# A change to a kernel

A Trainium2 kernel in raw Bass. Each change is traced through the code before it is run; then its result is given, and at the end why.

## The inputs

From the reference program:

~~~python
D_MODEL = 1024
BATCH = 1
SEQ = 256
DEPTH = 2
GRID_W = 64
CTX_LEN = 256
EPS = 1e-6
N_MOD = 6
SSD_HEADS = 16
SSD_HEAD_DIM = 64
SSD_INNER = SSD_HEADS * SSD_HEAD_DIM
SSD_GROUPS = 4
SSD_STATE = 128
SSD_CONV = 5
SSD_CHUNK = 128
SSD_BC = SSD_GROUPS * SSD_STATE
SSD_CONV_DIM = SSD_INNER + 2 * SSD_BC
SSD_STATE_COLS = SSD_CONV_DIM + 2 * SSD_HEADS
CF_CH = 1024
CF_KERNEL = 31
AB_IN = SSD_INNER + SSD_STATE_COLS + 2 * CF_CH
AB_OUT = SSD_INNER + CF_CH
HG_HEADS = 8
HG_DK = 128
HG_DV = D_MODEL // HG_HEADS
HG_KEY = HG_HEADS * HG_DK
HG_VAL = HG_HEADS * HG_DV
HG_CHUNK = 64
HG_IN = HG_KEY + 2 * HG_VAL + 2 * HG_KEY
N_EXPERTS = 16
N_EXPERT_GROUPS = 4
EXPERTS_PER_GROUP = N_EXPERTS // N_EXPERT_GROUPS
TOP_K = 2
D_EXPERT = 512
N_EVEN = (DEPTH + 1) // 2
N_ODD = DEPTH // 2
ROPE_THETA = 10000.0
NORM_EPS = 1e-6
NEG_INF = -1e30
TINY = 1e-30
D_FF = 2816
Q_BLOCK = 128
MLA_HEADS = 8
MLA_NOPE = 64
MLA_ROPE = 32
MLA_V = 64
MLA_Q_LORA = 256
MLA_KV_LORA = 128
GLA_HEADS = 4
def setup_inputs(seed=0):
    out = dict(first_inputs(seed))
    for name, value in second_inputs(seed + 1).items():
        if name != "x":
            out[name + "_2"] = value
    return out
def setup_inputs(seed=0):
    import zlib
    import numpy as np
    out = dict(_drawn_inputs(seed))
    spreads = {}
    factors = {'hg_lb': 4.181,
     'ffn_norm_2': 3.403,
     'mix_norm_2': 3.073,
     'mla_q_norm_2': 8.0,
     'mla_kv_norm_2': 8.0,
     'gla_b_a_2': 3.239,
     'gla_out_norm_2': 7.05,
     'nsa_pos_k_2': 8.0,
     'final_norm_2': 8.039,
     'nsa_pos_v_2': 8.0}
    for name, (base, spread) in spreads.items():
        noise = np.random.default_rng([zlib.crc32(name.encode()), seed]).standard_normal(out[name].shape)
        drawn = base * np.exp(spread * noise) if base else spread * noise
        out[name] = jnp.asarray(drawn.astype(out[name].dtype))
    for name, factor in factors.items():
        out[name] = (out[name] * factor).astype(out[name].dtype)
    return out
~~~

## The kernel

This version passes the check below. Parts that the changes do not touch are left out, as marked.

~~~python
from contextlib import ExitStack, contextmanager
import numpy as np
import concourse.bass as bass
from concourse import mybir
F32 = mybir.dt.float32
F32R = mybir.dt.float32r
U32 = mybir.dt.uint32
ALU = mybir.AluOpType
ACT = mybir.ActivationFunctionType
AX = mybir.AxisListType
P = 128
D = 1024
KD = D // P
SEQ = 256
TT = 2 * SEQ
NT = TT // P
# ... lines 17 to 26 left out
    VCOL[_name] = _n
    _n += _w
NV = _n
# ... lines 30 to 36 stand in the diff
    RCOL[_name] = _n
    _n += _w
NROUTE = _n
# ... lines 40 to 48 left out
class Ring:
    def __init__(self, nc, ctx):
        self.buf, self.landed, self.queue, self.sent, self.used, self.free_at = {}, {}, {}, {}, {}, {}
        for a, n in (("A", 4096), ("B", 4096), ("C", 2048), ("D", 2048)):
            self.buf[a] = ctx.enter_context(nc.sbuf_tensor(f"weights_{a}", [P, n], F32))
# ... lines 54 to 57 left out
    def load(self, sp, area, after, sem=None):
# ... lines 59 to 68 left out
def stage(nc, names):
    handles = {name: nc.alloc_semaphore(name=f"{name}_{nc.next_id()}") for name in names.split()}
    with nc.Block() as block:
        yield block, handles
    nc.clear_and_free_semaphores(list(handles.values()))
    nc.all_engine_barrier()
def chain(eng, sem, base=0):
    n = [0]
    def link(ins):
        n[0] += 1
        ins.then_inc(sem, 1)
        eng.wait_ge(sem, base + n[0])
        return n[0]
    return link
class Program:
    def __init__(self, nc, ctx, d, out):
        self.nc, self.ctx, self.d, self.out = nc, ctx, d, out
        sb = self.sb
        self.ring = Ring(nc, ctx)
        self.open_residual()
        self.H = sb(ctx, "normed", [P, KD, TT])
# ... lines 90 to 93 left out
        self.ps = ctx.enter_context(nc.psum_tensor("ps", [P, 8, 512], F32))
# ... lines 95 to 99 left out
    def sb(self, ctx, name, shape, dt=F32, side=None):
        return ctx.enter_context(self.nc.sbuf_tensor(f"{name}_{self.nc.next_id()}", shape, dt, side=side))
    def open_residual(self):
        self.residual = ExitStack()
        self.X = self.sb(self.residual, "residual", [P, KD, TT], F32, "right")
# ... lines 105 to 108 left out
    def c(self, name, n=P, p=P, off=0):
        c = CCOL[name] + off
        return self.cst[0:p, c:c + n]
# ... lines 112 to 153 left out
        nc, ring, ps, mod, d, cond = self.nc, self.ring, self.ps, self.mod, self.d, self.cond
# ... lines 155 to 228 left out
    def credit(self, engine, sem, column=1):
# ... lines 230 to 235 left out
    def rms_norm(self, src, dst, chunks, tokens, scale, shift=None, permuted=False, eps=None):
        nc, ps = self.nc, self.ps
        halves = [(c, slice(c * SEQ, (c + 1) * SEQ)) for c in range(tokens // SEQ)]
        with ExitStack() as ctx:
# ... lines 240 to 242 left out
            with stage(nc, "squared summed rooted inverted scaled shifted") as (block, s):
                @block.scalar
                def _(act):
# ... lines 246 to 250 left out
                    nc.scalar.activation(root[:], ps[:, 0, 0:tokens], ACT.Sqrt, bias=self.eps[:, 0:1],
                                         scale=1.0 / (chunks * P)).then_inc(s["rooted"], 1)
                    if shift is not None:
                        for k in range(chunks):
                            act.wait_ge(s["scaled"], (k + 1) * len(halves))
                            for c, t in halves:
                                nc.scalar.activation(dst(k, t), dst(k, t), ACT.Identity,
                                                     bias=shift(k, c)).then_inc(s["shifted"], 1)
                @block.tensor
                def _(pe):
                    for k in range(chunks):
                        pe.wait_ge(s["squared"], k + 1)
                        nc.tensor.matmul(ps[:, 0, 0:tokens], self.c("ones"), sq[:, k % 2, :],
                                         start=(k == 0), stop=(k == chunks - 1)).then_inc(s["summed"], 1)
# ... lines 265 to 293 left out
    def out_projection(self, panels, kchunks, rhs, layer, tokens, permuted=False, scale=None):
        nc, ring, ps, X = self.nc, self.ring, self.ps, self.X
        per = 4096 // kchunks // P
        SLOTS, AHEAD, PK = 4, 3, 8
        parts = kchunks // PK
        pieces = KD * parts
# ... lines 300 to 329 left out
                def _(sp):
                    for i, area in enumerate(panels):
                        ring.load(sp, area, per * parts * (i + 1), s["lo_done"])
# ... lines 333 to 385 left out
    def even_in(self, Z, XBC, U, dt_tok, LA):
        nc, ring, ps, H = self.nc, self.ring, self.ps, self.H
# ... lines 388 to 390 left out
        GATED, STATE = 16, 32
# ... lines 392 to 489 left out
                def _(sp):
                    sp.dma_start(wdt[:].rearrange("p k n -> p (k n)"), self.d["w_dt"]).then_inc(s["wdt_in"], 16)
                    sp.dma_start(drow[:], self.d["ssd_rows"].partition_broadcast(P)).then_inc(s["rows_in"], 16)
                    for i, area in enumerate(areas):
                        for h in range(4):
                            ring.load(sp, "CD"[h % 2], 4 * i + h + 1, s["m_used"])
                        ring.load(sp, area, 8 * (i + 1), s["lo_done"])
# ... lines 497 to 553 left out
                def _(pool):
                    nc.gpsimd.memset(U[:], 0.0).then_inc(s["u_zeroed"], 1)
                    nc.gpsimd.memset(XBC[:], 0.0).then_inc(s["x_zeroed"], 1)
# ... lines 557 to 649 left out
        nc, ps, H = self.nc, self.ps, self.H
# ... lines 651 to 656 left out
                def _(sp):
                    sp.dma_start(self.X[:].rearrange("p k t -> p (k t)"), self.d["x"]).then_inc(s["x_in"], 16)
                    sp.wait_ge(s["x_in"], 16)
# ... lines 660 to 696 left out
        nc, ps = self.nc, self.ps
# ... lines 698 to 700 left out
        orders = [[2, 3, 0, 1], [3, 2, 1, 0]]
        steps = [(d, t) for d in range(2) for t in orders[d]]
# ... lines 703 to 715 left out
                            last = nc.tensor.transpose(ps[:, i % 4, t * P:(t + 1) * P], xbc(i, t), self.c("ident"))
# ... lines 717 to 911 left out
                def _(dve):
                    for k in range(KD):
                        nc.vector.tensor_tensor(Z[:, k, :], Z[:, k, :], Y[:, k, :], ALU.mult).then_inc(s["gated"], 1)
# ... lines 915 to 930 left out
        nc, H = self.nc, self.H
        with stage(nc, "hi_done lo_done") as (block, s):
            @block.scalar
            def _(act):
                for k in range(KD):
                    nc.scalar.activation(hi[:, k, :], H[:, k, 0:tokens], ACT.Copy).then_inc(s["hi_done"], 1)
            @block.vector
            def _(dve):
                for k in range(KD):
                    dve.wait_ge(s["hi_done"], k + 1)
                    nc.vector.tensor_tensor(lo[:, k, :], H[:, k, 0:tokens], hi[:, k, :].bitcast(F32), ALU.subtract).then_inc(s["lo_done"], 1)
# ... lines 942 to 947 left out
        nc, ring, ps, X, H, d = self.nc, self.ring, self.ps, self.X, self.H, self.d
# ... lines 949 to 956 left out
        order, at = [], {}
# ... lines 958 to 1014 left out
            hid = self.sb(ctx, "hidden", [P, 512])
# ... lines 1016 to 1143 left out
                            last = nc.tensor.transpose(ps[:, HB, c * P:(c + 1) * P], hid[:, c * P:(c + 1) * P], self.c("ident"))
# ... lines 1145 to 1390 left out
        nc, ring, ps, X, H, d = self.nc, self.ring, self.ps, self.X, self.H, self.d
# ... lines 1392 to 1408 left out
        order, at = [], {}
# ... lines 1410 to 1461 left out
            hid = self.sb(ctx, "hidden", [P, 512])
# ... lines 1463 to 1601 left out
                            last = nc.tensor.transpose(ps[:, HB, c * P:(c + 1) * P], hid[:, c * P:(c + 1) * P], self.c("ident"))
# ... lines 1603 to 1804 left out
        nc, ring, ps, H = self.nc, self.ring, self.ps, self.H
# ... lines 1806 to 1821 left out
                def _(sp):
                    sp.dma_start(rows[:].rearrange("p l n -> p (l n)"), self.d["lb_rows"].partition_broadcast(P)).then_inc(s["rows_in"], 16)
                    for i, area in enumerate(areas):
                        ring.load(sp, area, KD * (i + 1), s["lo_done"])
# ... lines 1826 to 1926 left out
            def _(act):
                for t in range(NT):
                    nc.scalar.activation(LF[:, t, :], K[:, t, :], ACT.Ln).then_inc(s["ln_done"], 1)
            @block.vector
            def _(dve):
                for t in range(NT):
                    dve.wait_ge(s["ln_done"], t + 1)
                    nc.vector.tensor_scalar(K[:, t, :], K[:, t, :], -1.0, 1.0, ALU.mult, ALU.add).then_inc(s["k_done"], 1)
    def recurrence(self, units, lf, kt, kall, q, v, v2, mids, out, context):
        nc, ps, H = self.nc, self.ps, self.H
# ... lines 1937 to 1978 left out
                            last = nc.tensor.transpose(ps[:, KT, t * P:(t + 1) * P], kt(u, t), self.c("ident"))
# ... lines 1980 to 2113 left out
        nc, ps = self.nc, self.ps
# ... lines 2115 to 2127 left out
                def _(pe):
                    for j in range(pairs):
                        pe.wait_ge(s["squared"], j + 1)
                        nc.tensor.matmul(ps[:, j, :], self.c("ones"), sq[:, j, :, :].rearrange("p h t -> p (h t)"),
                                         start=True, stop=True).then_inc(s["summed"], 1)
# ... lines 2133 to 2164 left out
        nc, ps, X, R = self.nc, self.ps, self.X, self.R
# ... lines 2166 to 2172 left out
                def _(sp):
                    sp.dma_start(grow[:], self.d["final_rows"][0].partition_broadcast(P)).then_inc(s["gain_in"], 16)
# ... lines 2175 to 2194 left out
                    nc.vector.tensor_tensor(rstd[:], ssq[:, :, 0], ssq[:, :, 1], ALU.add).then_inc(s["summed"], 1)
# ... lines 2196 to 2205 left out
        nc, ps, R, H = self.nc, self.ps, self.R, self.H
# ... lines 2207 to 2237 left out
                        nc.vector.tensor_scalar(diag[:, t, :], self.c("ident"), rstd[:, t:t + 1], None, ALU.mult).then_inc(s["diag_made"], 1)
# ... lines 2239 to 2241 left out
    def row_projection(self, panels, rhs):
        nc, ring, ps, R = self.nc, self.ring, self.ps, self.R
        SLOTS, LEAD = 6, 5
# ... lines 2245 to 2254 left out
                def _(sp):
                    for i, area in enumerate(panels):
                        ring.load(sp, area, 4 * (i + 1), s["lo_done"])
# ... lines 2258 to 2304 left out
    def feed_forward(self, n):
        nc, ring, ps, R = self.nc, self.ring, self.ps, self.R
        BLOCKS, SLOTS, LEAD = 11, 6, 5
        used = {a: ring.used[a] for a in "ABCD"}
        order, at = [], {}
# ... lines 2310 to 2323 left out
        with ExitStack() as ctx:
# ... lines 2325 to 2329 left out
            hid = self.sb(ctx, "hidden", [P, 2, 256])
# ... lines 2331 to 2336 left out
            with stage(nc, "x_turned xh_done xl_done squared rooted inverted hi_done lo_done used silu_done hid_done hid_turned "
                           "hh_done hl_done added") as (block, s):
                @block.sync
                def _(sp):
                    for m, (kind, b, j) in enumerate(order):
                        if j == (3 if kind == "GU" else 1):
                            ring.load(sp, area_of(kind, b), m + 1, s["lo_done"])
# ... lines 2344 to 2347 left out
                            last = nc.tensor.transpose(ps[:, k, t * P:(t + 1) * P], R[:, t, k * P:(k + 1) * P], self.c("ident"))
# ... lines 2349 to 2432 left out
                def _(dve):
                    V = nc.vector
                    def lo(m):
# ... lines 2436 to 2443 left out
                    def hidden(b):
# ... lines 2445 to 2489 left out
                def _(sp):
                    sp.dma_start(pos[:], self.d["positions"].partition_broadcast(P)).then_inc(s["pos_in"], 16)
# ... lines 2492 to 2509 left out
                def _(act):
                    act.wait_ge(s["link"], 2 + 7 + 8)
                    nc.scalar.activation(sin, sin, ACT.Sin).then_inc(s["sines"], 1)
                    nc.scalar.activation(cos, cos, ACT.Sin).then_inc(s["sines"], 1)
    def rotate(self, jobs, cos, sin, swap):
        nc, ps = self.nc, self.ps
        with ExitStack() as ctx:
            part = self.sb(ctx, "rotated", [P, 2, 2, SEQ])
            with stage(nc, "swapped sin_done cos_done done") as (block, s):
                def wide(t, n):
                    return t.unsqueeze(1).to_broadcast([P, n, SEQ])
# ... lines 2521 to 2530 left out
                def _(dve):
                    for i, x in enumerate(jobs):
# ... lines 2533 to 2536 left out
                        nc.vector.tensor_tensor(part[:, i % 2, 0:n, :], ps[:, i % 2, 0:n * SEQ].rearrange("p (n t) -> p n t", n=n),
                                                wide(sin, n), ALU.mult).then_inc(s["sin_done"], 1)
# ... lines 2539 to 2541 left out
                @block.gpsimd
                def _(pool):
                    for i, x in enumerate(jobs):
# ... lines 2545 to 2703 stand in the diff
    def hybrid_mixer(self):
        nc, ring, ps, H = self.nc, self.ring, self.ps, self.H
        base = ring.chunks
        GAC = 3
        with ExitStack() as ctx:
# ... lines 2709 to 2711 left out
            GK = self.sb(ctx, "gla_k", [P, 2, SEQ])
# ... lines 2713 to 2724 left out
                def _(sp):
                    for dst, name in ((uq[:].rearrange("p k n -> p (k n)"), "w_uq"), (uk[:], "w_uk"), (uv[:], "w_uv"), (a2[:], "w_a2")):
                        sp.dma_start(dst, self.d[name]).then_inc(s["loaded"], 16)
                    sp.dma_start(ba[:], self.d["gla_ba"].partition_broadcast(P)).then_inc(s["loaded"], 16)
                    for i, area in enumerate(areas):
                        ring.load(sp, area, base + (4 * (i + 1) if i < 3 else 14))
# ... lines 2731 to 2781 left out
                            V.tensor_scalar(GQ[:, 2 * m + half, :], ps[:, m, 0:SEQ], self.c("half", 1, off=half), 0.125,
                                            ALU.mult, ALU.mult).then_inc(s["dve_read"], 1)
# ... lines 2784 to 2800 left out
            with ExitStack() as gla:
                spec = dict(units=[(h, 0) for h in range(4)], lf=lambda u, t: LA[:, t, (u // 2) * P:(u // 2 + 1) * P],
                            kt=lambda u, t: GK[:, t, (u // 2) * P:(u // 2 + 1) * P],
# ... lines 2804 to 2812 left out
            Q = self.sb(ctx, "mla_q", [P, 8, SEQ])
            K = self.sb(ctx, "mla_k", [P, 8, SEQ])
            V_ = self.sb(ctx, "mla_v", [P, 2, 512])
# ... lines 2816 to 2818 left out
            with stage(nc, "products act_read dve_read kr_done") as (block, s):
# ... lines 2820 to 2836 left out
                def _(act):
                    for h in range(8):
                        act.wait_ge(s["products"], 2 * h + 1)
                        nc.scalar.activation(Q[:, h, :], ps[:, 2 * (h % 2), 0:SEQ], ACT.Copy).then_inc(s["act_read"], 1)
                @block.vector
                def _(dve):
                    nc.vector.tensor_scalar(KR[:, 0, :], C[:, GAC, :], self.c("rot_rows", 1), None, ALU.mult).then_inc(s["kr_done"], 1)
                    for h in range(8):
                        dve.wait_ge(s["products"], 2 * h + 2)
                        nc.vector.tensor_copy(K[:, h, :], ps[:, 2 * (h % 2) + 1, 0:SEQ]).then_inc(s["dve_read"], 1)
                    for t in range(2):
                        dve.wait_ge(s["products"], 17 + t)
                        nc.vector.tensor_copy(V_[:, t, :], ps[:, 4 + t, :]).then_inc(s["dve_read"], 1)
            self.rope_tables(cos[:], sin[:], 0)
            self.rotate([Q[:, 2 * j:2 * j + 2, :] for j in range(4)] + [KR[:]], cos[:], sin[:], self.c("swap_mla"))
            with stage(nc, "added") as (block, s):
# ... lines 2853 to 2861 stand in the diff
        base = ring.chunks
# ... lines 2863 to 2869 stand in the diff
            VC = self.sb(ctx, "value_cmp", [P, 4, 64])
            GT = self.sb(ctx, "branch_gates", [P, 2, 48])
            cos = self.sb(ctx, "cos", [P, SEQ])
# ... lines 2873 to 2879 stand in the diff
                CM = self.sb(inner, "cmp_masked", [P, 2, 4, SEQ])
                with stage(nc, "w_in act_read dve_read g_sum g_done") as (block, s):
                    def dve_count(j):
# ... lines 2883 to 2917 left out
                    def _(act):
                        for n in range(8):
                            act.wait_ge(ring.chunk_done, base + n + 1)
                            nc.scalar.activation(QR[:, n, :], ps[:, n % 6, 0:SEQ], ACT.Copy).then_inc(s["act_read"], 1)
                        act.wait_ge(s["g_sum"], 1)
                        nc.scalar.activation(GT[:].rearrange("p t n -> p (t n)"), ps[:, 6, 0:96], ACT.Sigmoid).then_inc(s["g_done"], 1)
                    @block.vector
                    def _(dve):
                        for n in range(8, 16):
# ... lines 2927 to 2930 left out
                            else:
                                kv, pair = divmod(n - 12, 2)
                                for half in range(2):
                                    nc.vector.tensor_scalar(CM[:, kv, 2 * pair + half, :], ps[:, n % 6, 0:SEQ],
                                                            self.c("half", 1, off=half), None, ALU.mult).then_inc(s["dve_read"], 1)
# ... lines 2936 to 2939 left out
                self.rotate([QR[:, 2 * j:2 * j + 2, :] for j in range(4)] + [K[:, 2 * j:2 * j + 2, :] for j in range(2)],
                            cos[:], sin[:], self.c("swap_nsa"))
                FL = self.sb(inner, "windows", [P, 2, 4, NC, 32])
# ... lines 2943 to 2949 stand in the diff
                        nc.vector.memset(VC[:], 0.0).then_inc(s["vc_zero"], 1)
                        for kv in range(2):
                            pe_ = self.v(("pos_k", "pos_v")[kv], 0, 32)
# ... lines 2953 to 2957 left out
                                    nc.vector.scalar_tensor_tensor(out=o, in0=pos, scalar=self.c("half", 1, off=g % 2),
                                                                   in1=x[:, part_:part_ + NC, :], op0=ALU.mult,
                                                                   op1=ALU.add).then_inc(s["windows"], 1)
                        dve.wait_ge(s["k_sum"], 1)
                        nc.vector.tensor_copy(kraw[:], ps[:, 2, 0:4 * NC]).then_inc(s["k_copied"], 1)
# ... lines 2963 to 2971 left out
                        nc.vector.tensor_copy(VC[0:NC, :, :], ps[0:NC, 3, 0:256].rearrange("p (g n) -> p g n", g=4)).then_inc(s["k_copied"], 1)
                    @block.tensor
                    def _(pe):
# ... lines 2975 to 2981 left out
                        nc.tensor.matmul(ps[:, 2, 0:4 * NC], W2[:, 0, :], hid[:, 0, :], start=True, stop=True).then_inc(s["k_sum"], 1)
                        pe.wait_ge(s["silu_done"], 2)
# ... lines 2984 to 2986 left out
                        last.then_inc(s["v_sum"], 1)
                        pe.wait_ge(s["k_copied"], 1)
                        nc.tensor.matmul(ps[:, 4, 0:4 * NC], self.c("swap_nsa"), kraw[:], start=True, stop=True).then_inc(s["swapped"], 1)
                    @block.scalar
                    def _(act):
# ... lines 2992 to 3008 stand in the diff
        with ExitStack() as ctx:
            grow = self.sb(ctx, "final_gain_row", [P, D])
            sq = self.sb(ctx, "squares", [P, 2, D])
# ... lines 3012 to 3014 left out
            with stage(nc, "gain_in squared rooted inverted normed stored") as (block, s):
                @block.sync
                def _(sp):
                    sp.dma_start(grow[:], self.d["final_rows"][1].partition_broadcast(P)).then_inc(s["gain_in"], 16)
                    for t in range(2):
                        sp.wait_ge(s["normed"], t + 1)
                        sp.dma_start(self.out[t * P:(t + 1) * P, :], out[:, t, :]).then_inc(s["stored"], 16)
                    sp.wait_ge(s["stored"], 32)
                @block.scalar
                def _(act):
                    for t in range(2):
                        nc.scalar.activation(sq[:, t, :], R[:, t, :], ACT.Square, accum_out=ssq[:, t:t + 1]).then_inc(s["squared"], 1)
                    for t in range(2):
                        act.wait_ge(s["squared"], t + 1)
                        nc.scalar.activation(rstd[:, t:t + 1], ssq[:, t:t + 1], ACT.Sqrt, bias=self.eps[:, 0:1],
                                             scale=1.0 / D).then_inc(s["rooted"], 1)
# ... lines 3031 to 3042 left out
            def _(sp):
                sp.dma_start(self.out, self.X[:].rearrange("p k t -> p (k t)")).then_inc(s["stored"], 16)
                sp.wait_ge(s["stored"], 16)
def pack_panels(w, cols):
    k, n = w.shape
    return np.ascontiguousarray(w.reshape(k // P, P, n // cols, cols).transpose(2, 1, 0, 3)).reshape(n // cols, P, -1)
# ... lines 3049 to 3051 left out
def constants():
    c = np.zeros((P, NCONST), np.float32)
    i = np.arange(P)
    def put(name, a):
        c[:a.shape[0], CCOL[name]:CCOL[name] + a.shape[1]] = a
# ... lines 3057 to 3068 left out
    put("tie", np.tile((j[None, :] < j[:, None]).reshape(1, 16), (P, 1)))
    put("pair_sum", np.tile(np.eye(32)[:, 0:16], (4, 1)))
# ... lines 3071 to 3079 left out
    for name, starts, half in (("swap_mla", (64,), 16), ("swap_nsa", (0, 64), 32)):
        s = np.zeros((P, P), np.float32)
        for at in starts:
            for m in range(half):
                s[at + m + half, at + m] = -1.0
                s[at + m, at + m + half] = 1.0
        put(name, s)
    tri = np.where(i[None, :] <= i[:, None], 0.0, -1e30)
    put("causal_add", np.concatenate([np.zeros((P, P)), tri], 1))
    n = np.arange(16)
# ... lines 3090 to 3095 stand in the diff
    i, e = np.arange(P), np.arange(16)
    for name, a in (("route_row", i), ("route_base", P * e), ("route_over", P * (15 - e)), ("half_base", 64 * e), ("half_over", 64 * (15 - e)),
                    ("route_before", (e[None, :] < e[:, None]).reshape(-1)), ("tile_first", P * np.arange(24))):
        c[:, RCOL[name]:RCOL[name] + len(a)] = a
    c[:, RCOL["token_id"]:RCOL["token_id"] + 4] = i[:, None] + P * np.arange(4)[None, :]
    return c
def arrays_of(x):
# ... lines 3103 to 3164 left out
    w2 = [np.asarray(x[n])[0] for n in ("nsa_ck_w2_2", "nsa_cv_w2_2")]
    a["cmp_w2"] = np.concatenate([np.concatenate([w, w], 1) for w in w2], 1)
    w = np.asarray(x["nsa_w_in_2"])[0]
    wq = w[:, :1024].reshape(D, 2, 2, 4, 64).transpose(0, 1, 3, 2, 4).reshape(D, 1024)
# ... lines 3169 to 3175 stand in the diff
        p = Program(nc, ctx, d, out)
        p.plan()
        everything(p, stages)
# ... lines 3179 to 3226 left out
~~~

## The check

Each version is built for the chip and then run in the instruction-level simulator with its race detector on. The run must end, and the outputs must be finite and agree with the reference within bounds. A version can fail by a data race, a semaphore race, a deadlock, NaN or inf, wrong values, a read of memory that it has not written, or a refusal by the build. The simulator fills memory that was never written with NaN and refuses most reads of bytes that still belong to an earlier tile. The race detector takes semaphore waits and drains, with what follows from them, as order. Queue order serves between TensorE's matmuls and transposes, except in the row-tile case below; on another engine it does not order a compute instruction's write after an earlier compute instruction's read, whatever the distance. It also counts as data races, when nothing orders them, two engines on one PSUM bank and 32-partition quadrant, reads included; two matmuls from different row tiles of one tiling mode into one bank and quadrant; and two Pool instructions in which different Q7 cores both read or both write the same 16 partitions, the cores being counted from each operand's start partition. A wait on an engine's compute instruction covers its earlier compute instructions. Most reads of SBUF or PSUM bytes last written under another tensor's name are refused, padding included.

## Change 1, to the kernel above

~~~diff
--- before.py
+++ after.py
@@ -30,7 +30,8 @@
 ROWS = [("router_b", 64), ("dt_bias", 32), ("a_log", 32), ("pos", SEQ)]
 CONSTS = [("ident", P), ("ones", P), ("upper", P), ("lower", P), ("up64", P), ("lo64", P),
           ("xup64", P), ("xlo64", P), ("upper_x", P), ("lower_x", P), ("tie", 16), ("half", 2), ("ropef", 2), ("pair_sum", 16),
-          ("swap_mla", P), ("swap_nsa", P), ("rot_rows", 1), ("causal_add", 2 * P), ("cmp_mask", 32), ("cmp_add", 32)]
+          ("swap_mla", P), ("swap_nsa", P), ("rot_rows", 1), ("causal_add", 2 * P), ("cmp_mask", 32), ("cmp_add", 32),
+          ("cmp_spread", P), ("cmp_block", 8)]
 ROUTING = [("route_row", P), ("route_base", 16), ("route_over", 16), ("half_base", 16), ("half_over", 16), ("route_before", 256), ("tile_first", 24), ("token_id", 4)]
 RCOL, _n = {}, 0
 for _name, _w in ROUTING:
@@ -2545,159 +2546,221 @@
                         n = x.shape[1]
                         pool.wait_ge(s["swapped"], i + 1)
                         nc.gpsimd.tensor_tensor(x, x, wide(cos, n), ALU.mult).then_inc(s["cos_done"], 1)
-    def attention(self, heads, q, keys, values, scale, out, compressed=None, weights=None):
+    def attention(self, n, nb, queries, keys, values, scale, out, compressed=None, gates=None):
         nc, ps = self.nc, self.ps
-        nb = keys(0).shape[1]
         NC = 15
-        comp0 = nb * SEQ
-        width = comp0 + (P if compressed else 0)
-        na = nb + (1 if compressed else 0)
-        units = [(h, t) for h in range(heads) for t in range(2)]
+        units = [(c, t) for c in range(n) for t in range(2)]
         N = len(units)
         with ExitStack() as ctx:
-            PR = self.sb(ctx, "probs", [P, 2, width])
-            PT = self.sb(ctx, "probs_t", [P, 2, width])
-            negmax = self.sb(ctx, "neg_max", [P, 2, 4])
-            total = self.sb(ctx, "total", [P, 2, 4])
-            with stage(nc, "scores_done masked maxed exp_done link scaled transposed pt_copied summed o_copied") as (block, s):
-                def wide(t):
-                    return (t + 1) * P
+            PR = self.sb(ctx, "probs", [P, 2, 2, nb, SEQ])
+            PT = self.sb(ctx, "probs_t", [P, 2, 4 * nb * P])
+            DG = self.sb(ctx, "diagonals", [P, 2, 2 * nb, P])
+            negmax = self.sb(ctx, "neg_max", [P, 2, 2 * nb])
+            total = self.sb(ctx, "total", [P, 2, 2 * nb])
+            if compressed:
+                CP = self.sb(ctx, "cmp_probs", [P, 2, 16, 16])
+                CT = self.sb(ctx, "cmp_probs_t", [P, 4, P])
+                VB = self.sb(ctx, "cmp_value_blocks", [P, 16, 64])
+                ctot = self.sb(ctx, "cmp_total", [P, 2, 16])
+            with stage(nc, "scores_done masked maxed exp_done link scaled transposed pt_copied summed o_copied "
+                           "c_scores c_ready c_exp c_scaled c_turned ct_copied v_spread v_blocks") as (block, s):
                 def pieces(u):
-                    h, t = units[u]
-                    all_ = [(b * SEQ + kt * P, values(h, b, kt)) for b in range(nb) for kt in range(t + 1)]
-                    if compressed:
-                        all_.append((comp0, compressed[1](h)))
-                    return all_
+                    c, t = units[u]
+                    return [(a, b, kt) for a in range(2) for b in range(nb) for kt in range(t + 1)]
+                def view(buf, t):
+                    return buf.rearrange("p a b k -> p (a b) k")[:, :, 0:(t + 1) * P]
+                def score_bank(u, a):
+                    return ps[:, 2 * (u % 2) + a, 0:nb * SEQ]
                 @block.tensor
                 def _(pe):
                     def scores(u):
-                        h, t = units[u]
+                        c, t = units[u]
                         if u >= 2:
                             pe.wait_ge(s["masked"], u - 1)
-                        W = wide(t)
+                        W = (t + 1) * P
                         for b in range(nb):
-                            last = nc.tensor.matmul(ps[:, u % 2, b * SEQ:b * SEQ + W], q(h)[:, t * P:(t + 1) * P],
-                                                    keys(h)[:, b, 0:W], start=True, stop=True)
-                        if compressed:
-                            last = nc.tensor.matmul(ps[:, 2 + u % 2, 0:NC], q(h)[:, t * P:(t + 1) * P], compressed[0](h),
-                                                    start=True, stop=True)
+                            for a in range(2):
+                                last = nc.tensor.matmul(score_bank(u, a)[:, b * SEQ:b * SEQ + W], queries(c, a)[:, t * P:(t + 1) * P],
+                                                        keys(c, a)[:, b, 0:W], start=True, stop=True)
                         last.then_inc(s["scores_done"], 1)
+                    def compressed_scores():
+                        for t in range(2):
+                            for c in range(n):
+                                for a in range(2):
+                                    col = P * t + 16 * c
+                                    last = nc.tensor.matmul(ps[:, 7 - a, col:col + NC], queries(c, a)[:, t * P:(t + 1) * P],
+                                                            compressed[0](c, a), start=True, stop=True)
+                        last.then_inc(s["c_scores"], 1)
+                        nc.tensor.matmul(ps[:, 5, 0:SEQ], self.c("cmp_spread", P, p=NC), compressed[1],
+                                         start=True, stop=True).then_inc(s["v_spread"], 1)
+                    def compressed_turns():
+                        pe.wait_ge(s["c_scaled"], 1)
+                        for i in range(4):
+                            last = nc.tensor.transpose(ps[:, 7, i * P:(i + 1) * P],
+                                                       CP[:, i // 2, 8 * (i % 2):8 * (i % 2) + 8, :].rearrange("p h n -> p (h n)"), self.c("ident"))
+                        last.then_inc(s["c_turned"], 1)
                     def transposes(u):
                         pe.wait_ge(s["scaled"], u + 1)
                         if u >= 1:
                             pe.wait_ge(s["pt_copied"], u)
-                        for i, (col, _) in enumerate(pieces(u)):
-                            last = nc.tensor.transpose(ps[:, 4 + i // 4, (i % 4) * P:(i % 4 + 1) * P],
-                                                       PR[:, u % 2, col:col + P], self.c("ident"))
+                        if compressed and u == 1:
+                            pe.wait_ge(s["v_blocks"], 2)
+                        for i, (a, b, kt) in enumerate(pieces(u)):
+                            last = nc.tensor.matmul(ps[:, 4 + i // 4, (i % 4) * P:(i % 4 + 1) * P], PR[:, u % 2, a, b, kt * P:(kt + 1) * P],
+                                                    DG[:, u % 2, a * nb + b, :], start=True, stop=True)
                         last.then_inc(s["transposed"], 1)
                     def product(u):
-                        h, t = units[u]
+                        c, t = units[u]
                         pe.wait_ge(s["pt_copied"], u + 1)
                         if u >= 2:
                             pe.wait_ge(s["o_copied"], u - 1)
-                        lo = 64 * (h % 2)
-                        js = pieces(u)
-                        for i, (_, val) in enumerate(js):
-                            last = nc.tensor.matmul(ps[lo:lo + 64, 6 + u % 2, 0:P], val, PT[:, u % 2, i * P:(i + 1) * P],
-                                                    start=(i == 0), stop=(i == len(js) - 1))
+                        if compressed and u == 0:
+                            pe.wait_ge(s["ct_copied"], 1)
+                            pe.wait_ge(s["v_blocks"], 2)
+                        at = {p: i for i, p in enumerate(pieces(u))}
+                        steps = [(b, kt) for b in range(nb) for kt in range(t + 1)]
+                        for i, (b, kt) in enumerate(steps):
+                            for a in range(2):
+                                j = at[a, b, kt]
+                                last = nc.tensor.matmul(ps[64 * a:64 * a + 64, 6 + u % 2, 0:P], values(c, a, b, kt),
+                                                        PT[:, u % 2, j * P:(j + 1) * P], start=(i == 0),
+                                                        stop=(i == len(steps) - 1 and not compressed))
+                        if compressed:
+                            for a in range(2):
+                                last = nc.tensor.matmul(ps[64 * a:64 * a + 64, 6 + u % 2, 0:P], VB[:, 8 * a + c, :],
+                                                        CT[:, 2 * t + a, :], start=False, stop=True)
                         last.then_inc(s["summed"], 1)
                     scores(0)
+                    if compressed:
+                        compressed_scores()
                     scores(1)
                     for u in range(N):
                         if u + 2 < N:
                             scores(u + 2)
                         transposes(u)
+                        if compressed and u == 0:
+                            compressed_turns()
                         if u >= 1:
                             product(u - 1)
                     product(N - 1)
                 @block.vector
                 def _(dve):
                     V = nc.vector
-                    linked = [0]
-                    def link(ins):
-                        linked[0] += 1
-                        ins.then_inc(s["link"], 1)
-                        dve.wait_ge(s["link"], linked[0])
+                    link = chain(dve, s["link"])
                     def mask_and_max(u):
-                        h, t = units[u]
-                        W, b2 = wide(t), u % 2
+                        c, t = units[u]
+                        W, b2 = (t + 1) * P, u % 2
                         dve.wait_ge(s["scores_done"], u + 1)
                         if u >= 2:
                             dve.wait_ge(s["transposed"], u - 1)
-                        pr = PR[:, b2, 0:comp0].rearrange("p (b k) -> p b k", b=nb)[:, :, 0:W]
-                        sc = ps[:, u % 2, 0:comp0].rearrange("p (b k) -> p b k", b=nb)[:, :, 0:W]
-                        if compressed:
-                            link(V.scalar_tensor_tensor(out=PR[:, b2, comp0:comp0 + NC], in0=ps[:, 2 + u % 2, 0:NC], scalar=scale,
-                                                        in1=self.c("cmp_add", NC, off=16 * t), op0=ALU.mult, op1=ALU.add))
-                        V.scalar_tensor_tensor(out=pr, in0=sc, scalar=scale,
-                                               in1=self.c("causal_add", W, off=P * (1 - t)).unsqueeze(1).to_broadcast([P, nb, W]),
-                                               op0=ALU.mult, op1=ALU.add).then_inc(s["masked"], 1)
+                        pr = view(PR[:, b2], t)
+                        sc = ps[:, 2 * b2:2 * b2 + 2, 0:nb * SEQ].rearrange("p a (b k) -> p a b k", b=nb)
+                        for a in range(2):
+                            ins = V.scalar_tensor_tensor(out=PR[:, b2, a, :, 0:W], in0=sc[:, a, :, 0:W], scalar=scale,
+                                                         in1=self.c("causal_add", W, off=P * (1 - t)).unsqueeze(1).to_broadcast([P, nb, W]),
+                                                         op0=ALU.mult, op1=ALU.add)
+                            if a == 0:
+                                link(ins)
+                        ins.then_inc(s["masked"], 1)
                         dve.wait_ge(s["masked"], u + 1)
                         if u >= 2:
-                            dve.wait_ge(s["exp_done"], na * (u - 1))
-                        if compressed:
-                            V.tensor_reduce(negmax[:, b2, nb:nb + 1], PR[:, b2, comp0:comp0 + NC], AX.X, ALU.max, negate=True)
-                        V.tensor_reduce(negmax[:, b2, 0:nb], pr, AX.X, ALU.max, negate=True).then_inc(s["maxed"], 1)
+                            dve.wait_ge(s["exp_done"], 2 * nb * (u - 1))
+                        V.tensor_reduce(negmax[:, b2, :], pr, AX.X, ALU.max, negate=True).then_inc(s["maxed"], 1)
                     def normalise(u):
-                        h, t = units[u]
-                        W, b2 = wide(t), u % 2
-                        dve.wait_ge(s["exp_done"], na * (u + 1))
-                        pr = PR[:, b2, 0:comp0].rearrange("p (b k) -> p b k", b=nb)[:, :, 0:W]
-                        tt = total[:, b2, 0:na]
-                        if compressed:
-                            pc = PR[:, b2, comp0:comp0 + NC]
-                            link(V.tensor_tensor(pc, pc, self.c("cmp_mask", NC, off=16 * t), ALU.mult))
-                            link(V.tensor_reduce(total[:, b2, nb:nb + 1], pc, AX.X, ALU.add))
+                        c, t = units[u]
+                        b2 = u % 2
+                        dve.wait_ge(s["exp_done"], 2 * nb * (u + 1))
+                        tt = total[:, b2, :]
                         link(V.tensor_scalar(tt, tt, 1e-30, None, ALU.max))
                         link(V.reciprocal(tt, tt))
-                        if weights:
-                            link(V.tensor_tensor(tt, tt, weights(h, t), ALU.mult))
-                        if compressed:
-                            V.tensor_scalar(pc, pc, total[:, b2, nb:nb + 1], None, ALU.mult)
-                        V.tensor_tensor(pr, pr, total[:, b2, 0:nb].unsqueeze(2).to_broadcast([P, nb, W]), ALU.mult).then_inc(s["scaled"], 1)
+                        if gates:
+                            link(V.tensor_tensor(tt.rearrange("p (a b) -> p a b", a=2), tt.rearrange("p (a b) -> p a b", a=2), gates[0](c, t), ALU.mult))
+                        V.tensor_tensor(DG[:, b2], self.c("ident").unsqueeze(1).to_broadcast([P, 2 * nb, P]),
+                                        tt.unsqueeze(2).to_broadcast([P, 2 * nb, P]), ALU.mult).then_inc(s["scaled"], 1)
+                    def compressed_max():
+                        dve.wait_ge(s["c_scores"], 1)
+                        for t in range(2):
+                            for a in range(2):
+                                sc = ps[:, 7 - a, t * P:(t + 1) * P].rearrange("p (c n) -> p c n", n=16)
+                                link(V.scalar_tensor_tensor(out=CP[:, t, 8 * a:8 * a + 8, 0:NC], in0=sc[:, :, 0:NC], scalar=scale,
+                                                            in1=self.c("cmp_add", NC, off=16 * t).unsqueeze(1).to_broadcast([P, 8, NC]),
+                                                            op0=ALU.mult, op1=ALU.add))
+                        both = CP[:].rearrange("p t h n -> p (t h) n")
+                        top = ctot[:].rearrange("p t h -> p (t h)")
+                        link(V.tensor_reduce(top, both[:, :, 0:NC], AX.X, ALU.max))
+                        V.tensor_tensor(both[:, :, 0:NC], both[:, :, 0:NC], top.unsqueeze(2).to_broadcast([P, 32, NC]),
+                                        ALU.subtract).then_inc(s["c_ready"], 1)
+                    def compressed_shares():
+                        dve.wait_ge(s["c_exp"], 1)
+                        both = CP[:].rearrange("p t h n -> p (t h) n")
+                        top = ctot[:].rearrange("p t h -> p (t h)")
+                        for t in range(2):
+                            link(V.tensor_tensor(CP[:, t, :, 0:NC], CP[:, t, :, 0:NC],
+                                                 self.c("cmp_mask", NC, off=16 * t).unsqueeze(1).to_broadcast([P, 16, NC]), ALU.mult))
+                        link(V.tensor_reduce(top, both[:, :, 0:NC], AX.X, ALU.add))
+                        link(V.tensor_scalar(top, top, 1e-30, None, ALU.max))
+                        link(V.reciprocal(top, top))
+                        for t in range(2):
+                            for a in range(2):
+                                of = ctot[:, t, 8 * a:8 * a + 8].rearrange("p (f q) -> p f q", f=2)
+                                link(V.tensor_tensor(of, of, gates[1](t, a), ALU.mult))
+                        V.tensor_tensor(both[:, :, 0:NC], both[:, :, 0:NC], top.unsqueeze(2).to_broadcast([P, 32, NC]),
+                                        ALU.mult).then_inc(s["c_scaled"], 1)
+                    def value_blocks():
+                        dve.wait_ge(s["v_spread"], 1)
+                        blocks = self.c("cmp_block", 8).rearrange("p (f q) -> p f q", f=2).unsqueeze(3).to_broadcast([P, 2, 4, 64])
+                        rep = ps[:, 5, 0:SEQ].rearrange("p (f a d) -> p f a d", f=2, a=2)
+                        for a in range(2):
+                            V.tensor_tensor(VB[:, 8 * a:8 * a + 8, :].rearrange("p (f q) d -> p f q d", f=2),
+                                            rep[:, :, a, :].unsqueeze(2).to_broadcast([P, 2, 4, 64]), blocks, ALU.mult).then_inc(s["v_blocks"], 1)
                     if compressed:
-                        link(V.memset(PR[:], 0.0))
+                        link(V.memset(CP[:], 0.0))
                     mask_and_max(0)
+                    if compressed:
+                        compressed_max()
                     for u in range(N):
                         if u + 1 < N:
                             mask_and_max(u + 1)
                         normalise(u)
+                        if compressed and u == 0:
+                            compressed_shares()
+                            value_blocks()
                 @block.scalar
                 def _(act):
                     def exps(u):
-                        h, t = units[u]
-                        W, b2 = wide(t), u % 2
+                        c, t = units[u]
+                        W, b2 = (t + 1) * P, u % 2
                         act.wait_ge(s["maxed"], u + 1)
                         if u >= 2:
                             act.wait_ge(s["scaled"], u - 1)
-                        for b in range(nb):
-                            pr = PR[:, b2, b * SEQ:b * SEQ + W]
-                            nc.scalar.activation(pr, pr, ACT.Exp, bias=negmax[:, b2, b:b + 1],
-                                                 accum_out=total[:, b2, b:b + 1]).then_inc(s["exp_done"], 1)
-                        if compressed:
-                            pc = PR[:, b2, comp0:comp0 + NC]
-                            nc.scalar.activation(pc, pc, ACT.Exp, bias=negmax[:, b2, nb:nb + 1]).then_inc(s["exp_done"], 1)
+                        for a in range(2):
+                            for b in range(nb):
+                                pr, i = PR[:, b2, a, b, 0:W], a * nb + b
+                                nc.scalar.activation(pr, pr, ACT.Exp, bias=negmax[:, b2, i:i + 1],
+                                                     accum_out=total[:, b2, i:i + 1]).then_inc(s["exp_done"], 1)
                     def copy_transposed(u):
-                        n = len(pieces(u))
+                        w = P * len(pieces(u))
                         act.wait_ge(s["transposed"], u + 1)
                         if u >= 2:
                             act.wait_ge(s["summed"], u - 1)
-                        m = min(n, 4)
-                        ins = nc.scalar.activation(PT[:, u % 2, 0:m * P], ps[:, 4, 0:m * P], ACT.Copy)
-                        if n > 4:
-                            ins = nc.scalar.activation(PT[:, u % 2, 4 * P:5 * P], ps[:, 5, 0:P], ACT.Copy)
-                        ins.then_inc(s["pt_copied"], 1)
+                        nc.scalar.activation(PT[:, u % 2, 0:w], ps[:, 4:6, :].rearrange("p a n -> p (a n)")[:, 0:w], ACT.Copy).then_inc(s["pt_copied"], 1)
                     def copy_output(u):
-                        h, t = units[u]
-                        lo = 64 * (h % 2)
+                        c, t = units[u]
                         act.wait_ge(s["summed"], u + 1)
-                        nc.scalar.activation(out(h)[lo:lo + 64, t * P:(t + 1) * P], ps[lo:lo + 64, 6 + u % 2, 0:P],
+                        nc.scalar.activation(out(c)[:, t * P:(t + 1) * P], ps[:, 6 + u % 2, 0:P],
                                              ACT.Copy).then_inc(s["o_copied"], 1)
                     exps(0)
+                    if compressed:
+                        act.wait_ge(s["c_ready"], 1)
+                        both = CP[:].rearrange("p t h n -> p (t h) n")[:, :, 0:NC]
+                        nc.scalar.activation(both, both, ACT.Exp).then_inc(s["c_exp"], 1)
                     for u in range(N):
                         if u + 1 < N:
                             exps(u + 1)
                         copy_transposed(u)
+                        if compressed and u == 0:
+                            act.wait_ge(s["c_turned"], 1)
+                            nc.scalar.activation(CT[:].rearrange("p i n -> p (i n)"), ps[:, 7, :], ACT.Copy).then_inc(s["ct_copied"], 1)
                         if u >= 1:
                             copy_output(u - 1)
                     copy_output(N - 1)
@@ -2853,9 +2916,9 @@
                 @block.vector
                 def _(dve):
                     nc.vector.tensor_tensor(K[:], K[:], KR[:].to_broadcast([P, 8, SEQ]), ALU.add).then_inc(s["added"], 1)
-            self.attention(8, lambda h: Q[:, h, :], lambda h: K[:, h:h + 1, :],
-                           lambda h, b, kt: V_[:, kt, h * 64:(h + 1) * 64], float(np.float32(96.0) ** np.float32(-0.5)),
-                           lambda h: H[:, h // 2, 0:SEQ])
+            self.attention(4, 1, lambda c, a: Q[:, 2 * c + a, :], lambda c, a: K[:, 2 * c + a:2 * c + a + 1, :],
+                           lambda c, a, b, kt: V_[:, kt, (2 * c + a) * 64:(2 * c + a + 1) * 64],
+                           float(np.float32(96.0) ** np.float32(-0.5)), lambda c: H[:, c, 0:SEQ])
         self.row_projection("BA", lambda k: H[:, k, 0:SEQ])
     def sparse_mixer(self):
         nc, ring, ps, H = self.nc, self.ring, self.ps, self.H
@@ -2863,7 +2926,7 @@
         areas = "BABAB"
         NC = 15
         with ExitStack() as ctx:
-            Q = self.sb(ctx, "nsa_q", [P, 16, SEQ])
+            QR = self.sb(ctx, "nsa_q", [P, 8, SEQ])
             K = self.sb(ctx, "nsa_k", [P, 4, SEQ])
             V = self.sb(ctx, "nsa_v", [P, 2, 512])
             KC = self.sb(ctx, "key_cmp", [P, 4, NC])
@@ -2873,7 +2936,6 @@
             sin = self.sb(ctx, "sin", [P, SEQ])
             self.rope_tables(cos[:], sin[:], 1)
             with ExitStack() as inner:
-                QR = self.sb(inner, "nsa_q_raw", [P, 8, SEQ])
                 wg = self.sb(inner, "w_branch_gates", [P, KD, 48])
                 W1 = self.sb(inner, "w_cmp1", [P, 2, 4096])
                 W2 = self.sb(inner, "w_cmp2", [P, 2, P])
@@ -2943,7 +3005,7 @@
                 hid = self.sb(inner, "cmp_hidden", [P, 2, 4 * NC])
                 kraw = self.sb(inner, "cmp_key_raw", [P, 4 * NC])
                 part = self.sb(inner, "cmp_key_part", [P, 4 * NC])
-                with stage(nc, "windows hidden silu_done k_sum v_sum k_copied swapped link q_masked vc_zero") as (block, s):
+                with stage(nc, "windows hidden silu_done k_sum v_sum k_copied swapped link vc_zero") as (block, s):
                     @block.vector
                     def _(dve):
                         link = chain(dve, s["link"])
@@ -2992,17 +3054,15 @@
                         for kv in range(2):
                             act.wait_ge(s["hidden"], kv + 1)
                             nc.scalar.activation(hid[:, kv, :], ps[:, kv, 0:4 * NC], ACT.Silu).then_inc(s["silu_done"], 1)
-                    @block.gpsimd
-                    def _(pool):
-                        for h in range(16):
-                            g = h // 4
-                            nc.gpsimd.tensor_scalar(Q[:, h, :], QR[:, (g // 2) * 4 + h % 4, :], self.c("half", 1, off=g % 2), None,
-                                                    ALU.mult).then_inc(s["q_masked"], 1)
-            self.attention(16, lambda h: Q[:, h, :], lambda h: K[:, 2 * (h // 8):2 * (h // 8) + 2, :],
-                           lambda h, b, kt: V[:, kt, b * SEQ + (h // 4) * 64:b * SEQ + (h // 4 + 1) * 64], 0.125,
-                           lambda h: H[:, h // 2, 0:SEQ],
-                           compressed=(lambda h: KC[:, h // 4, :], lambda h: VC[:, h // 4, :]),
-                           weights=lambda h, t: GT[:, t, 3 * h:3 * h + 3])
+            def half(a):
+                return slice(64 * a, 64 * a + 64)
+            by_group = GT[:].rearrange("p t (g q n) -> p t g q n", g=4, n=3)
+            self.attention(8, 2, lambda c, a: QR[half(a), c, :], lambda c, a: K[half(a), 2 * (c // 4):2 * (c // 4) + 2, :],
+                           lambda c, a, b, kt: V[:, kt, b * SEQ + (2 * (c // 4) + a) * 64:b * SEQ + (2 * (c // 4) + a + 1) * 64], 0.125,
+                           lambda c: H[:, c, 0:SEQ],
+                           compressed=(lambda c, a: KC[half(a), 2 * (c // 4) + a, :], VC[0:NC, :, :].rearrange("p g d -> p (g d)")),
+                           gates=(lambda c, t: by_group[:, t, 2 * (c // 4):2 * (c // 4) + 2, c % 4, 0:2],
+                                  lambda t, a: by_group[:, t, :, :, 2].rearrange("p (f a) q -> p f a q", a=2)[:, :, a, :]))
         self.row_projection("AB", lambda k: H[:, k, 0:SEQ])
     def finish(self):
         nc, R = self.nc, self.R
@@ -3090,6 +3150,8 @@
     seen = np.concatenate([(16 * n[None, :] + 31 <= i[:, None] + P * t) & (n < 15)[None, :] for t in range(2)], 1)
     put("cmp_mask", seen)
     put("cmp_add", np.where(seen, 0.0, -1e30))
+    put("cmp_spread", (np.arange(P)[None, :] % 16 == i[:, None]) & (i[:, None] < 15))
+    put("cmp_block", np.arange(8)[None, :] == i[:, None] // 16)
     return c
 def routing_constants():
     c = np.zeros((P, NROUTE), np.float32)
@@ -3169,7 +3231,8 @@
     a["nsa_in"] = pack_panels(np.concatenate(
         [wq, w[:, 1536:1792], w[:, 2048:2304], w[:, 1024:1536], w[:, 1792:2048], w[:, 2304:2560]], 1), 512)
     a["nsa_g"] = np.ascontiguousarray(w[:, 2560:2608].reshape(D, 16, 3)[:, :, [1, 2, 0]].reshape(KD, P, 48).transpose(1, 0, 2)).reshape(P, KD * 48)
-    a["nsa_out"] = pack_panels(np.asarray(x["nsa_w_out_2"])[0], 512)
+    by_pair = np.asarray(x["nsa_w_out_2"])[0].reshape(2, 2, 4, 64, D).transpose(0, 2, 1, 3, 4).reshape(D, D)
+    a["nsa_out"] = pack_panels(by_pair, 512)
     return a
 def build(nc, d, out, stages=None):
     with ExitStack() as ctx:
~~~

### Trace

1. The hunks in order.
- `CONSTS`: adds `cmp_spread` (128 columns) and `cmp_block` (8).
- `attention`: units become head pairs (c, t). New tiles are `DG`, `CP`, `CT`, `VB`, `ctot`. Scores go to banks `2*(u%2)+a`, compressed scores to banks 7 and 6, spread values to bank 5, probability turns to banks 4-5, compressed turns to bank 7, outputs to `6+u%2`. Eight new semaphores.
- MLA call: n=4, nb=1, operands on all 128 partitions.
- `sparse_mixer`: `Q` removed, `QR` moved to the outer context, Pool block and `q_masked` removed.
- NSA call: n=8, nb=2, operands sliced by `half(a)`, new `gates` views.
- `constants`: fills the two new constants.
- `arrays_of`: rows of `nsa_w_out_2` permuted.

2. Row tiles on TensorE. In NSA, a=0 reads partitions 0-63 and a=1 reads 64-127, so these are different row tiles. `score_bank(u, a)` gives banks 0,1 for u=0, 2,3 for u=1, 0,1 for u=15. A bank always sees the same a. `compressed_scores` writes `ps[:, 7 - a, ...]`: a=0 to bank 7, a=1 to bank 6. The highest column is 128+112+15=255. The `cmp_spread` matmul has K=15 from partition 0 into bank 5; the later writers of banks 4-7 use K=128 from partition 0. No bank takes two row tiles of one mode. Each lhsT and rhs pair starts on the same partition.

3. Score banks against their reader. `scores(u)` waits `masked >= u-1`, the count after `mask_and_max(u-2)`; the a=0 read is linked before it. `scores(2)` waits 1, `scores(15)` waits 14. `mask_and_max(u)` waits `scores_done >= u+1`. Ordered both ways.

4. `PR`, `DG`, `negmax`, `total`. The mask write to slot u%2 waits `transposed >= u-1`, after TensorE read `PR` and `DG` of u-2. Does `normalise(u)` overwrite `DG` too early? It follows `mask_and_max(u)`, which held that wait. `negmax` is rewritten after `exp_done >= 2*nb*(u-1)`; `exps` posts 2*nb per unit: 4 for NSA (u=2 waits 4, `normalise(15)` waits 64), 2 for MLA. `exps(u)` waits `scaled >= u-1` before `accum_out` rewrites `total`. At t=0 only columns 0:128 are written, and `view`, `exps` and `pieces` (kt=0) read only those, so the removed `PR` memset is not missed.

5. Banks 4 and 5. Does `transposes` reach bank 5 while `value_blocks` reads it? u=0 has 2·2·1=4 pieces, all in bank 4. u=1 has 8 pieces and holds `pe.wait_ge(s["v_blocks"], 2)`. `copy_transposed(0)` reads w=512, bank 4 only; `copy_transposed(1)` reads 1024 after `transposed >= 2`, which follows that wait. `transposes(u)` waits `pt_copied >= u`, and the `PT` slot is rewritten after `summed >= u-1`. In MLA w is 256 or 512, within `PT`'s 512.

6. Banks 6 and 7. VectorE reads both in `compressed_max`, each read linked, after `c_scores`. `compressed_turns` writes bank 7 after `c_scaled`, which comes later on VectorE. ScalarE reads bank 7 after `c_turned`. `product(0)` writes bank 6 after `ct_copied`, which follows all of that; `product(1)` writes bank 7 behind the same wait. `product(u)` waits `o_copied >= u-1`. Both halves open with `start=(i == 0)`, in quadrants 0-1 and 2-3. The Trainium skill, "PSUM — Partial Sum Buffer", states that groups in different quadrants of a bank are independent; its warning concerns groups sharing a quadrant, which these do not. The `start=False` matmul with `VB` adds onto columns already written.

7. Neighbours on one engine. In `compressed_max` the final subtract reads `top` and increments `c_ready`. The next write of `top` is in `compressed_shares`, after `c_exp`, which ScalarE posts after waiting on `c_ready`. The two `VB` writes cover disjoint slices. `link(V.memset(CP[:], 0.0))` writes column 15, which the transposes read. `CT` is filled over 512 columns, the four transposes. The removed Pool block took only `q_masked`, which no printed line waits on.

8. Deadlock. PE: scores 0, compressed, scores 1, scores 2 (masked 1), `transposes(0)` (scaled 1). DVE: `mask_and_max(0)`, `compressed_max`, `mask_and_max(1)`, `normalise(0)` (exp_done 4, from `exps(0)`), shares (`c_exp`), blocks. ACT: `exps(0)`, compressed Exp, `exps(1)` (maxed 2), copy 0, `CT` copy. `compressed_turns` precedes `scores(3)`. Then `mask_and_max(2)` needs transposed 1, already posted. ACT runs `exps(2)`, copy 1, `copy_output(0)` (summed 1); `product(0)` needs only `pt_copied` 1, `ct_copied`, `v_blocks`. No cycle appears. Each semaphore has a single incrementing engine.

9. Values of the turn. `PR.T @ DG` gives out[k, q] = PR[q, k]·tt[q], the normalised transpose. `DG` index `a*nb+b` equals `i` in `exps` and the `(a b)` order of `view`.

10. Head map. `wq` orders columns (f, q, a, d), so chunk c=4f+q, half a is head 8f+4a+q, group 2f+a. The removed block agrees: `QR[:, (g//2)*4 + h%4]`, half g%2. `K` index 2·(c//4) equals the old 2·(h//8). The `V` column uses group 2f+a. `gates[0]` takes groups 2f..2f+1, head q, slots 0:2, shape [a, b]; `gates[1]` takes slot 2 as [f, q], matching `ctot[8a + c]`. `KC[half(a), 2f+a]` equals the old product with masked Q, which selected half g%2; the lines writing `KC` are left out. Output chunk c, partition 64a+d, is ordered (f, q, a, d); `transpose(0, 2, 1, 3, 4)` of (f, a, q, d) gives that. MLA heads 2c, 2c+1 land in `H[:, c]` halves as before.

11. Compressed product. Transpose i=2t+a puts row 16c'+n on partitions, read as `CT[:, 2*t + a]`. Spread gives row p = `VC[p%16]`, zero at p%16=15. `rep` splits g as (f a). `VB[p, 8a+4f+q] = rep[p,f,a]·[p//16 == 4f+q]`, so only block c contributes. For c=5, a=1: rows 80-95, group 3, head 13. Correct. Rows with nothing visible get exp(0)=1, are masked to 0, and the total is clamped at 1e-30.

12. Operands and space. `value_blocks` has one PSUM input and three free dims. `DG`'s two SBUF inputs both start at partition 0. The read `ps[:, 4:6, :]` stays inside a partition row; the Trainium skill, "Advanced Engine Details and Errata", states that trn2 can read several banks in one instruction. NSA tiles: `PR` 8, `PT` 8, `DG` 4, `CP` 2, `CT` 2, `VB` 4 KiB, 28 against 10 before, while `Q` (16) gives way to `QR` (8): net +10 KiB, and 16 KiB less in the inner stage. Constants grow 544 bytes kernel-wide. The total cannot be formed, as the other allocations are left out.

13. Weighing. No printed line yields a race, an unwritten read or a wrong index. The riskiest new access is `transposes(1)` writing bank 5 against `value_blocks`, closed by `pe.wait_ge(s["v_blocks"], 2)`; next is bank 7, closed by the `ct_copied` wait. Residual risk lies in space and in the unseen `KC` lines. The version is expected to pass.

Verdict before the run: it passes the check (chance of passing: 77 in 100).

### Result

The version passed the check. It also gave the right result on a Trainium2 chip.

## Why change 1 passed

A near version failed with a data race:

~~~text
PsumBankConflict: PSUM bank conflict (core 0): PE WRITE(ps) and the earlier Activation READ(ps) both use PSUM bank 6, partitions 0-31, and nothing orders them: the earlier instruction is Activation instruction #1292 and engine PE is only synchronized with Activation instructions through #1291.
Prior Instruction I-22148 : ACT Activation wait:S[summed_21909]>=1 out=[dt.float32@normed_50_set:[[4096, 128], [1, 128]]] in=[dt.float32@ps_set+3072:[[4096, 128], [1, 128]], 0, 1, 0] func=ActivationFunctionType.Copy  update:S[o_copied_21910]++1
[cut]
~~~

From that version to this one (the hunks that bear on the fault; 5 others are left out):

~~~diff
--- before.py
+++ after.py
@@ -2621,12 +2623,11 @@
                             for a in range(2):
                                 j = at[a, b, kt]
-                                last = nc.tensor.matmul(ps[64 * a:64 * a + 64, 6, (u % 2) * P:(u % 2 + 1) * P], values(c, a, b, kt),
+                                last = nc.tensor.matmul(ps[64 * a:64 * a + 64, 6 + u % 2, 0:P], values(c, a, b, kt),
                                                         PT[:, u % 2, j * P:(j + 1) * P], start=(i == 0),
                                                         stop=(i == len(steps) - 1 and not compressed))
                         if compressed:
                             for a in range(2):
-                                h = 8 * (c // 4) + 4 * a + c % 4
-                                last = nc.tensor.matmul(ps[64 * a:64 * a + 64, 6, (u % 2) * P:(u % 2 + 1) * P], VB[:, h, :],
-                                                        CT[:, 2 * t + h // 8, :], start=False, stop=True)
+                                last = nc.tensor.matmul(ps[64 * a:64 * a + 64, 6 + u % 2, 0:P], VB[:, 8 * a + c, :],
+                                                        CT[:, 2 * t + a, :], start=False, stop=True)
                         last.then_inc(s["summed"], 1)
                     scores(0)
@@ -2743,5 +2748,5 @@
                         c, t = units[u]
                         act.wait_ge(s["summed"], u + 1)
-                        nc.scalar.activation(out(c)[:, t * P:(t + 1) * P], ps[:, 6, (u % 2) * P:(u % 2 + 1) * P],
+                        nc.scalar.activation(out(c)[:, t * P:(t + 1) * P], ps[:, 6 + u % 2, 0:P],
                                              ACT.Copy).then_inc(s["o_copied"], 1)
                     exps(0)
~~~

The most fragile place is the output accumulator in `product`: TensorE writes unit u while ScalarE may still be copying unit u-1. The wait meant for that reader, `pe.wait_ge(s["o_copied"], u - 1)` for u >= 2, reaches no later than `copy_output(u-2)`; the `pt_copied >= u+1` wait reaches no later either, since ScalarE issues `copy_transposed(u)` before `copy_output(u-1)`. That suffices because `ps[64 * a:64 * a + 64, 6 + u % 2, 0:P]` alternates banks, and `copy_output` reads `ps[:, 6 + u % 2, 0:P]`: unit u shares a bank with u-2, never with u-1.

The deciding rule comes from the Trainium skill, "PSUM — Partial Sum Buffer": two engines on one bank and quadrant collide even at disjoint columns, so the guard goes by bank, not by address. The message agrees with it.

The near version kept both slots in one bank, `ps[64 * a:64 * a + 64, 6, (u % 2) * P:(u % 2 + 1) * P]`. The message's earlier instruction waits `summed >= 1`, increments `o_copied` and reads offset 3072 = 6·512, so it is `copy_output(0)` on bank 6. The TensorE write is cut from the message; it is likely `product(1)`, which writes columns 128:256 after `pt_copied >= 2` and has no `o_copied` wait. ScalarE issues `copy_transposed(1)` just before `copy_output(0)`, which fits #1291 and #1292. The near version on a chip: not run.

The trace in hindsight. Step 6 decided it, with `6+u%2` from step 1 and the `o_copied >= u-1` wait, though it never stated that alternating banks is what makes that wait enough. Step 13 named banks 5 and 7 as riskiest; the near run points at the output bank instead.

Step 2 is false in "the highest column is 128+112+15=255": the slice ends at 255 exclusive, so the highest column written is 254. Step 2 is also false in "0,1 for u=15": 15 % 2 is 1, so unit 15 uses banks 2 and 3; that a bank always sees the same a still holds.

Steps 10 and 12 rested on left-out lines (the writer of `KC`, the other allocations). The result settles both: the build found space and the values agree, on the chip as well.

To carry over. When a change double-buffers a PSUM result between TensorE and a copying engine, check that consecutive slots lie in different banks or quadrants, not merely different columns. A wait that lags two trips orders only the slot of u-2.
